# A change to a kernel

A Trainium2 kernel in raw Bass. Each change is traced through the code before it is run; then its result is given, and at the end why.

## The inputs

From the reference program:

~~~python
D_MODEL = 1024
BATCH = 1
SEQ = 512
DEPTH = 2
DEC_BATCH = 1
DEC_SEQ = 1024
PAST_LEN = 128
HEAD_DIM = 64
GRID_W = 64
Q_BLOCK = 128
ROT_DIM = HEAD_DIM // 4
ROPE_THETA = 500000.0
AXIAL_THETA = 10000.0
A_PATTERNS = ((128, 1), (512, 4), (2048, 16))
A_HEADS_PER_GROUP = 4
A_GROUPS = len(A_PATTERNS)
A_WIDTH = A_GROUPS * A_HEADS_PER_GROUP * HEAD_DIM
A_OUT = A_HEADS_PER_GROUP * HEAD_DIM
B_Q_HEADS = 12
B_KV_HEADS = 4
B_Q_WIDTH = B_Q_HEADS * HEAD_DIM
B_KV_WIDTH = B_KV_HEADS * HEAD_DIM
AB_IN = 3 * A_WIDTH + B_Q_WIDTH + 2 * B_KV_WIDTH
AB_OUT = A_OUT + B_Q_WIDTH
C_Q_HEADS = 16
C_KV_HEADS = 4
C_RADIUS = 128
C_Q_WIDTH = C_Q_HEADS * HEAD_DIM
C_KV_WIDTH = C_KV_HEADS * HEAD_DIM
C_IN = C_Q_WIDTH + 2 * C_KV_WIDTH
N_EXPERTS = 16
EXPERT_FF = 1024
CAPACITY_FACTOR = 2
N_EVEN = (DEPTH + 1) // 2
N_ODD = DEPTH // 2
NEG_INF = -1e30
EPS = 1e-6
kernel_name = "hybrid_dilated_axial_sink_ec_encoder"
_drawn_inputs = setup_inputs
def setup_inputs(seed: int = 0) -> dict:
    key = jax.random.key(seed)
    ks = jax.random.split(key, 20)
    f32 = jnp.float32
    def nrm(k, shape, scale):
        return jax.random.normal(k, shape, f32) * scale
    def gain(k, shape):
        return 1.0 + 0.05 * jax.random.normal(k, shape, f32)
    return {
        "x_prompt": nrm(ks[0], (BATCH, SEQ, D_MODEL), 1.0),
        "x_sample": nrm(ks[1], (DEC_BATCH, DEC_SEQ, D_MODEL), 1.0),
        "norm_mix": gain(ks[2], (DEPTH, D_MODEL)),
        "norm_ffn": gain(ks[3], (DEPTH, D_MODEL)),
        "w_in_ab": nrm(ks[4], (N_EVEN, D_MODEL, AB_IN), D_MODEL ** -0.5),
        "qn_a": gain(ks[5], (N_EVEN, A_GROUPS, HEAD_DIM)),
        "kn_a": gain(ks[6], (N_EVEN, A_GROUPS, HEAD_DIM)),
        "qn_b": gain(ks[7], (N_EVEN, HEAD_DIM)),
        "kn_b": gain(ks[8], (N_EVEN, HEAD_DIM)),
        "w_out_ab": nrm(ks[9], (N_EVEN, AB_OUT, D_MODEL), AB_OUT ** -0.5),
        "w_in_c": nrm(ks[10], (N_ODD, D_MODEL, C_IN), D_MODEL ** -0.5),
        "qn_c": gain(ks[11], (N_ODD, HEAD_DIM)),
        "kn_c": gain(ks[12], (N_ODD, HEAD_DIM)),
        "sink_c": nrm(ks[13], (N_ODD, C_Q_HEADS), 0.5),
        "w_out_c": nrm(ks[14], (N_ODD, C_Q_WIDTH, D_MODEL), C_Q_WIDTH ** -0.5),
        "w_router": nrm(ks[15], (DEPTH, D_MODEL, N_EXPERTS), D_MODEL ** -0.5),
        "w_gate": nrm(ks[16], (DEPTH, N_EXPERTS, D_MODEL, EXPERT_FF), D_MODEL ** -0.5),
        "w_up": nrm(ks[17], (DEPTH, N_EXPERTS, D_MODEL, EXPERT_FF), D_MODEL ** -0.5),
        "w_down": nrm(ks[18], (DEPTH, N_EXPERTS, EXPERT_FF, D_MODEL), EXPERT_FF ** -0.5),
    }
def setup_inputs(seed=0):
    import zlib
    import numpy as np
    out = dict(_drawn_inputs(seed))
    spreads = {}
    factors = {'norm_mix': 2.91,
     'qn_a': 5.127,
     'kn_a': 5.827,
     'qn_b': 5.88,
     'kn_b': 5.768,
     'qn_c': 5.93,
     'kn_c': 6.644,
     'sink_c': 8.0}
    for name, (base, spread) in spreads.items():
        noise = np.random.default_rng([zlib.crc32(name.encode()), seed]).standard_normal(out[name].shape)
        drawn = base * np.exp(spread * noise) if base else spread * noise
        out[name] = __import__('jax').numpy.asarray(drawn.astype(out[name].dtype))
    for name, factor in factors.items():
        out[name] = (out[name] * factor).astype(out[name].dtype)
    return out
~~~

## The kernel

This version passes the check below. Parts that the changes do not touch are left out, as marked.

~~~python
from contextlib import ExitStack
import numpy as np
import concourse.bass as bass
from concourse import mybir
F32 = mybir.dt.float32
F32R = mybir.dt.float32r
U32 = mybir.dt.uint32
ALU = mybir.AluOpType
ACT = mybir.ActivationFunctionType
AX = mybir.AxisListType
P = 128
SEQ, DEC_SEQ = 512, 1024
TOK = SEQ + DEC_SEQ
NT = TOK // P
PT = SEQ // P
D = 1024
KD = D // P
HD = 64
GROUPS = 4
B_NQ, C_NQ = 3, 4
A_OUT = 4 * HD
NE, FF = 16, 1024
CAP_P, CAP_S = 2 * SEQ // NE, 2 * DEC_SEQ // NE
CAP = CAP_P + CAP_S
EPS = 1e-6
SCALE = HD ** -0.5
REC = HD + 2
BLK = 4
WQ = 4
STRIDES = {"b": (1, 1), "c": (1, 1), "a1": (1, 1), "a4": (4, 4), "a16": (4, 8)}
# ... lines 31 to 42 left out
    for kind in ("a1", "a4", "a16"):
# ... lines 44 to 55 left out
    own = np.arange(P)[None]
# ... lines 57 to 59 left out
class Phase:
    def __init__(self, nc, state):
        self.nc, self.state = nc, state
        self.mem, self.sems, self.names = ExitStack(), ExitStack(), []
        state["n"] += 1
    def sb(self, name, shape, dt=F32):
        return self.mem.enter_context(self.nc.sbuf_tensor(f"{name}_{self.state['n']}", shape, dt))
    def psum(self, name, shape):
        return self.mem.enter_context(self.nc.psum_tensor(f"{name}_{self.state['n']}", shape, F32))
    def sem(self, name):
        s = self.sems.enter_context(self.nc.semaphore(f"{name}_{self.state['n']}"))
        self.names.append(s)
        return s
    def pool_dma_sem(self, name):
        return self.state["kept"].enter_context(self.nc.semaphore(f"{name}_{self.state['n']}"))
# ... lines 75 to 82 left out
class Chain:
    def __init__(self, eng, sem, base=0):
        self.eng, self.sem, self.base, self.n = eng, sem, base, 0
# ... lines 86 to 102 left out
def pipeline(eng, stages, peel=0):
    deepest = max(lag for _, lag in stages)
    first = min(NT, (max(deepest + 2, peel) + 1) // 2 * 2)
# ... lines 106 to 122 left out
def keys(kind, t):
# ... lines 124 to 130 left out
    first, last = max(start, t - 1), min(end, t + 2)
    base = MASKS["c" if kind == "c" else "a"][0]
    return first, last - first, base + (first - t + 1) * P
def token_rows(rows, t, kind):
    g = t >= PT
    stride, first, n, u = STRIDES[kind][g], SEQ * g, (SEQ, DEC_SEQ)[g], t - PT * g
# ... lines 137 to 145 stand in the diff
        self.units, self.groups = [], []
        for i, kind in enumerate(self.kinds):
            if self.dense:
                for t in range(0, PT, 2):
                    for h in range(self.nq):
                        self.unit(i, [(h, t), (h, t + 1)], True)
                for t in range(PT, NT):
                    for h in range(self.nq):
                        self.unit(i, [(h, t)], True)
            else:
                for t in range(NT):
                    for h in range(0, self.nq, 2):
                        self.unit(i, [(h, t), (h + 1, t)], h == 0)
        self.group_of = {u: g for g, us in enumerate(self.groups) for u in us}
        self.norms = [(i, t) for i in range(self.N) if fresh[i] for t in range(NT)]
        self.norm_of = {(i, t): n for n, (i, t) in enumerate(self.norms)}
        self.events = self.dense_order() if self.dense else self.banded_order()
        self.count_batches()
# ... lines 164 to 183 left out
    def banded_order(self):
        pairs, events, started = self.nq // 2, [], bool(self.norm_of.get((0, 0)) == 0)
# ... lines 186 to 192 stand in the diff
                if 0 <= g:
                    events.append(("R", g * pairs + j))
                if 0 <= g + 1 < self.total:
# ... lines 196 to 209 left out
    def dense_order(self):
        per = len(self.units) // self.N
        prompt = self.nq * PT // 2
        plan = [("P", p) for p in range(PT + 2)] + [("S", 0), ("S", 1)]
        for i in range(self.N):
            us = [("U", i * per + x) for x in range(per)]
            tiles = [("P", i * NT + t) for t in range(PT + 2 if i == 0 else PT, NT)]
            last = i == self.N - 1
# ... lines 218 to 224 left out
            if not last:
                n = len(rest)
                for j in range(PT):
                    where.setdefault(max(5, HELD + 1 + j * (n - HELD - 1 - 4) // (PT - 1)), []).append(("P", (i + 1) * NT + j))
# ... lines 229 to 236 stand in the diff
            nonlocal turned
# ... lines 238 to 240 left out
        for kind, n in plan:
# ... lines 242 to 262 left out
    def count_batches(self):
        self.batch0, self.copies, n_act, n_dve = [0], [], 0, 0
        last_in, self.before = {}, {}
# ... lines 266 to 276 left out
        for e in self.events:
# ... lines 278 to 280 left out
            if e[0] == "R":
                for k in range(len(self.units[e[1]][2])):
                    self.room["R", e[1], k] = len(self.rooms)
                    self.rooms.append(("R", e[1], k))
    def spot(self, u, k):
# ... lines 286 to 292 stand in the diff
    NS = len(steps)
    nq, nkv = steps[0]["nq"], steps[0]["nkv"]
    turns = steps[0]["w"].shape[0] - 1
    nh = nq + nkv
    NC = (nq + 2 * nkv) * HD
    dense, raw_out = name == "b", name == "a"
    KC = 512 if dense else 3 * P
    W = 64 if dense else 16
    S1, R1 = (2, 16) if dense else (1, 8)
    OC = REC if raw_out else HD
    N = turns * NS
    total = N * NT
    KW = KD // WQ
# ... lines 306 to 309 left out
    XH = {"b": 4, "a": 2, "c": 3}[name]
    HC = D // 2
# ... lines 312 to 329 stand in the diff
    mx = ph.sb("mx", [P, 2])
# ... lines 331 to 361 left out
    const_in, ident_in, gn_in = ph.sem("const_in"), ph.sem("ident_in"), ph.sem("gn_in")
    w_in = [ph.sem(f"w_in{x}") for x in range(RING)]
    x_in = [ph.sem(f"x_in{x}") for x in range(XH)]
    x_turned, x_high, x_low = ph.sem("x_turned"), ph.sem("x_high"), ph.sem("x_low")
    x_squared, rt_ready = ph.sem("x_squared"), ph.sem("rt_ready")
    w_high, w_split = ph.sem("w_high"), ph.sem("w_split")
# ... lines 368 to 376 left out
    NCONST = 1 + NS + (masks is not None) + (sink is not None)
# ... lines 378 to 388 stand in the diff
        return psT[:, work.room[key] % 2]
# ... lines 390 to 392 left out
    with nc.Block() as block:
        @block.sync
        def _(sp):
            halves = 2 * len(work.norms)
            def load_x(x):
                if x >= halves:
                    return
                i, t = work.norms[x // 2]
                if x >= XH:
                    sp.wait_ge(x_squared, x - XH + 1)
# ... lines 403 to 425 stand in the diff
            if masks is not None:
                sp.dma_start(maskf[:, :], masks).then_inc(const_in, 16)
            if sink is not None:
                sp.dma_start(sinks[:, :], sink).then_inc(const_in, 16)
# ... lines 430 to 432 left out
            for e in events:
# ... lines 434 to 438 left out
                if e[0] == "V":
                    for p in tile_done(e[1]):
                        s, turn, t = place(p)
                        sp.wait_ge(o_done, e[1] + 1)
                        sp.dma_start(steps[s]["out"](turn, t), osb[:, p % OR].rearrange("p h c -> p (h c)"))\
                          .then_inc(stored[p % OR], 16)
            for x in range(OR):
                sp.wait_ge(stored[x], 16 * (total // OR))
        @block.gpsimd
        def _(pool):
# ... lines 449 to 460 left out
            def head_roots(p):
# ... lines 462 to 466 left out
                pool.tensor_tensor(xg[:, b, :], xr[:, b, :], gains[:, s, :], ALU.mult).then_inc(gained, 1)
# ... lines 468 to 477 left out
                chain.link(pool.tensor_scalar(ms[:, b, :], ss[:, b, :], 1.0 / HD, em[:, steps[s]["order"], t:t + 1],
                                              ALU.mult, ALU.add))
                pool.tensor_tensor(rstd[:, b, :], ms[:, b, :], half[:, :], ALU.pow).then_inc(rstd_ready, 1)
            first = True
            for e in events:
                if e[0] == "N" and e[2] == 1:
                    token_root(e[1])
                if e[0] == "P" and e[2] == 1:
                    if first:
                        pool.wait_ge(const_in, 16 * NCONST)
                        first = False
                    head_roots(e[1])
# ... lines 490 to 498 stand in the diff
                if n >= 2:
                    act.wait_ge(rt_ready, n - 1)
                act.activation(xb[:, x % XH], xb[:, x % XH], ACT.Square, accum_out=ssx[:, n % 2, h:h + 1]).then_inc(x_squared, 1)
            def x_high_part(n, h):
                act.wait_ge(x_turned, 2 * n + h + 1)
                act.copy(hTh[:, h * KD // 2:(h + 1) * KD // 2, tile_cols(work.norms[n][1])],
                         room_of("N", n, h).rearrange("p (k c) -> p k c", c=P)).then_inc(x_high, 1)
            def evacuate(p):
# ... lines 507 to 514 left out
                act.mul(V[:, t, :], psP[:, nh * HD:NC], rt[:, steps[s]["order"], t:t + 1]).then_inc(evacuated, 1)
# ... lines 516 to 520 left out
            def high(p):
                ps = room_of("T", p)
                act.wait_ge(turned, p + 1)
                act.copy(qT[:, 0:2 * pairs, tile_cols(p)].rearrange("p (a b) c -> p a b c", b=2),
                         spread(ps[:, 0:pairs * P].rearrange("p (a c) -> p a c", c=P), 2, 2))
                if single:
                    act.copy(qT[0:HD, nq - 1, tile_cols(p)], ps[0:HD, pairs * P:pairs * P + P])
                act.copy(kT[:, :, 0, tile_cols(p)], ps[:, kblk:TC].rearrange("p (h c) -> p h c", c=P)).then_inc(high_out, 1)
# ... lines 529 to 560 left out
            for e in events:
# ... lines 562 to 576 left out
                if e[0] == "P":
                    exponentials_up_to(scored_units - dense)
                    squares()
# ... lines 580 to 587 stand in the diff
        @block.vector
        def _(dve):
            chain = Chain(dve, dve_order)
            def constants():
                dve.wait_ge(const_in, 16 * NCONST)
                if sink is not None:
# ... lines 594 to 604 stand in the diff
                ks, tc = slice(h * KD // 2, (h + 1) * KD // 2), tile_cols(work.norms[n][1])
                dve.tensor_tensor(hTl[:, ks, tc], room_of("N", n, h).rearrange("p (k c) -> p k c", c=P),
                                  hTh[:, ks, tc].bitcast(F32), ALU.subtract).then_inc(x_low, 1)
# ... lines 608 to 635 left out
            def low(p):
# ... lines 637 to 709 left out
            for e in events:
# ... lines 711 to 734 left out
                if e[0] == "V":
                    output(e[1])
                    if dense:
# ... lines 738 to 744 stand in the diff
                r = work.room[key]
                if r >= 2:
                    kind, n, *k = work.rooms[r - 2]
# ... lines 748 to 753 left out
            def turn_x(n, h):
                x = 2 * n + h
                pe.wait_ge(x_in[x % XH], 16 * (x // XH) + 16)
# ... lines 757 to 760 left out
            def project(p, half):
# ... lines 762 to 764 left out
                n = [work.norm_of[j, t] for j in range(i + 1) if (j, t) in work.norm_of]
                if n:
# ... lines 767 to 776 stand in the diff
                pe.wait_ge(normed, p + 1)
                room_free(("T", p))
                for c in range(0, nq * HD, P):
# ... lines 780 to 839 left out
AFF_ROWS = 112
EARLY = 8
def choose(dve, chain, best, at, aff, rows, columns):
    for c in columns:
        e8 = slice(8 * c, 8 * c + 8)
# ... lines 845 to 860 stand in the diff
    yb = ph.sb("yb", [P, 2, D])
    hb = ph.sb("hb", [P, 2, D])
    sq = ph.sb("sq", [P, D])
    oTh = ph.sb("oTh", [P, 2, KD, P], F32R)
    oTl = ph.sb("oTl", [P, 2, KD, P], F32R)
    hT = ph.sb("hT", [P, KD, P])
    ss, ms, rstd = ph.sb("ss", [P, 1]), ph.sb("ms", [P, 1]), ph.sb("rstd", [P, 1])
    lmax, lsum, lrec = ph.sb("lmax", [P, 1]), ph.sb("lsum", [P, 1]), ph.sb("lrec", [P, 1])
    le, la = ph.sb("le", [P, NE]), ph.sb("la", [P, NE])
    if arec is not None:
        rec = ph.sb("rec", [P, 2, 3, 4, REC])
# ... lines 872 to 875 left out
    ps_t = ph.psum("ps_t", [P, KD, P])
    ps_y = ph.psum("ps_y", [P, D])
# ... lines 878 to 885 stand in the diff
    multiplied, y_ready, squared = ph.sem("multiplied"), ph.sem("y_ready"), ph.sem("squared")
    rstd_ready, h_ready, h_turned, hT_out = ph.sem("rstd_ready"), ph.sem("h_ready"), ph.sem("h_turned"), ph.sem("hT_out")
    routed, lmax_ready, lexp, aff_ready = ph.sem("routed"), ph.sem("lmax_ready"), ph.sem("lexp"), ph.sem("aff_ready")
    a_turned, a_out, cleared = ph.sem("a_turned"), ph.sem("a_out"), ph.sem("cleared")
# ... lines 890 to 899 left out
    def aff_place(n):
        t = ORDER[n]
        row, t = (0, t) if t < PT else (64 + 32 * ((t - PT) // PT), (t - PT) % PT)
        return aff[row:row + NE, t * P:(t + 1) * P]
# ... lines 904 to 911 stand in the diff
                    sp.wait_ge(turned, n - 1)
                if ME:
                    sp.dma_start(rec[:, b].rearrange("p s j c -> p s (j c)"),
                                 arec.rearrange("s (t p) c -> t p s c", p=P)[ORDER[n]]).then_inc(o_in[b], 16)
                for rows, c in o_parts:
                    sp.dma_start(ob[:, b, c:c + rows.shape[1]], tiles(rows)[ORDER[n]]).then_inc(o_in[b], 16)
            def load_x(n):
                b = n % 2
                if n >= 2:
                    sp.wait_ge(y_ready, n - 1)
                sp.dma_start(xb[:, b, :], tiles(x_rows)[ORDER[n]]).then_inc(x_in[b], 16)
            def store(n):
                b = n % 2
                sp.wait_ge(y_ready, n + 1)
                sp.dma_start(tiles(y_rows)[ORDER[n]], yb[:, b, :]).then_inc(y_st[b], 16)
# ... lines 927 to 938 stand in the diff
            load_x(1)
            ph.clear_previous(sp)
# ... lines 941 to 948 left out
            for b in range(2):
                sp.wait_ge(y_st[b], 16 * NT // 2)
                sp.wait_ge(h_st[b], 16 * NT // 2)
        @block.gpsimd
        def _(pool):
            chain = Chain(pool, pool_order)
            chain.link(pool.memset(half[:, :], -0.5))
            for n in range(NT):
                wait_alone(pool, squared, n + 1, tally)
                chain.link(pool.tensor_scalar(ms[:, :], ss[:, :], 1.0 / D, EPS, ALU.mult, ALU.add))
                pool.tensor_tensor(rstd[:, :], ms[:, :], half[:, :], ALU.pow).then_inc(rstd_ready, 1)
# ... lines 960 to 967 stand in the diff
                    if n >= 2:
                        act.wait_ge(multiplied, 2 * (n - 1))
                    act.copy(oTh[:, n % 2], ps_t[:, :, :]).then_inc(oh_out, 1)
# ... lines 971 to 976 left out
                for n in at_step(s, 4):
                    act.wait_ge(lmax_ready, n + 1)
                    act.activation(le[:, :], ps_l[:, 0:NE], ACT.Exp, bias=lmax[:, :], scale=1.0,
                                   accum_out=lsum[:, :]).then_inc(lexp, 1)
                if ME:
# ... lines 982 to 990 stand in the diff
                        act.wait_ge(routed, n)
                    act.copy(hT[:, :, :], ps_h[:, :, :]).then_inc(hT_out, 1)
        @block.vector
        def _(dve):
# ... lines 995 to 997 left out
            def merge_start(n):
# ... lines 999 to 1002 left out
                dve.tensor_tensor(rw[:, :, :], spread(nmin[:, :], 2, 3), nb, ALU.subtract).then_inc(merge_max, 1)
# ... lines 1004 to 1015 left out
            def w_low(q):
# ... lines 1017 to 1022 stand in the diff
                    dve.wait_ge(multiplied, 2 * n + 2)
                    dve.wait_ge(x_in[b], 16 * (n // 2 + 1))
# ... lines 1025 to 1027 left out
                for n in at_step(s, 4):
                    dve.wait_ge(routed, n + 1)
                    dve.tensor_reduce(lmax[:, :], ps_l[:, 0:NE], AX.X, ALU.max, negate=True).then_inc(lmax_ready, 1)
# ... lines 1031 to 1033 left out
                for n in at_step(s, 4):
# ... lines 1035 to 1037 left out
                    if n >= 1:
                        dve.wait_ge(a_turned, n)
                    dve.tensor_scalar(la[:, :], le[:, :], lrec[:, :], None, ALU.mult).then_inc(aff_ready, 1)
                for n in at_step(s, 1):
                    dve.wait_ge(oh_out, n + 1)
                    dve.tensor_tensor(oTl[:, n % 2], ps_t[:, :, :], oTh[:, n % 2].bitcast(F32), ALU.subtract).then_inc(ol_out, 1)
                for n in at_step(s, 3):
                    b = n % 2
                    if n == 0:
                        dve.wait_ge(const_in, 32)
# ... lines 1048 to 1050 left out
                    dve.scalar_tensor_tensor(hb[:, b, :], yb[:, b, :], rstd[:, :], gb[:, :], ALU.mult, ALU.mult)\
                       .then_inc(h_ready, 1)
# ... lines 1053 to 1061 stand in the diff
                        dve.wait_ge(cleared, 2)
                    dve.tensor_copy(aff_place(n), ps_a[0:NE, 0:P]).then_inc(a_out, 1)
                    if n == 2 * PT - 1:
                        dve.wait_ge(a_out, n + 1)
                    if 2 * PT - 1 <= n < 2 * PT + 2:
                        done = 3 * (n - 2 * PT + 1)
                        choose(dve, chain, best, at, aff, slice(64, AFF_ROWS),
# ... lines 1069 to 1075 stand in the diff
                pe.wait_ge(o_in[n % 2], OIN * 16 * (n // 2 + 1))
# ... lines 1077 to 1083 stand in the diff
                if part == 0:
                    pe.wait_ge(ol_out, n + 1)
                    if n >= 1:
                        pe.wait_ge(y_ready, n)
                for k in range(part * KD // 2, (part + 1) * KD // 2):
                    if n == 0 and k % KW == 0:
                        pe.wait_ge(w_split, k // KW + 1)
# ... lines 1091 to 1095 left out
            def turn_h(n):
                pe.wait_ge(h_ready, n + 1)
# ... lines 1098 to 1104 stand in the diff
                    pe.wait_ge(const_in, 32)
                pe.wait_ge(hT_out, n + 1)
# ... lines 1107 to 1110 left out
                ins.then_inc(routed, 1)
            def turn_a(n):
# ... lines 1113 to 1119 stand in the diff
                for n in at_step(s, 2):
                    multiply(n, 0)
# ... lines 1122 to 1130 left out
class TopK:
    def __init__(self, ph, ps, lists, ident, idx, gate):
        n = AFF_ROWS
        self.aff, self.best, self.at = lists
        self.atf = ph.sb("atf", [n, CAP_S])
        self.back, self.backf = ph.sb("back", [n, CAP_S]), ph.sb("backf", [n, CAP_S])
        self.cols, self.late = ph.sb("cols", [P, 4 * n]), ph.sb("late", [P, 3, NE])
        self.ps, self.ident, self.idx, self.gate = ps, ident, idx, gate
        self.order, self.found, self.turned = ph.sem("topk_order"), ph.sem("found"), ph.sem("topk_turned")
        self.chosen = ph.sem("chosen")
    def vector(self, dve):
        best, at, atf, aff = self.best, self.at, self.atf, self.aff
        back, backf, cols, late, n = self.back, self.backf, self.cols, self.late, AFF_ROWS
        first, second = slice(64, 64 + NE), slice(96, 96 + NE)
# ... lines 1145 to 1162 left out
        dve.tensor_tensor(self.idx[:, 32:32 + NE], ib, late[:, 2, :], ALU.add).then_inc(self.chosen, 1)
        dve.wait_ge(self.chosen, 1)
    def tensor(self, pe):
        n = AFF_ROWS
        pe.wait_ge(self.found, 1)
        for k, rows in enumerate((self.best, self.atf, self.back, self.backf)):
            ins = pe.transpose(self.ps[:, k * n:(k + 1) * n], rows[:, :], self.ident[0:n, 0:n])
# ... lines 1170 to 1182 stand in the diff
    xs, xp = ph.sb("xs", [P, D]), ph.sb("xp", [CAP_P, D])
    xT = ph.sb("xT", [P, KD, 2, CAP], F32R)
# ... lines 1185 to 1187 left out
    hT = ph.sb("hT", [P, FF // P, 2 * CAP], F32R)
# ... lines 1189 to 1193 left out
    ps_g = ph.psum("ps_g", [P, 2, 512])
    ps_u = ph.psum("ps_u", [P, 2, 512])
# ... lines 1196 to 1202 stand in the diff
    silu_done, hid_done, h_high, h_low = ph.sem("silu_done"), ph.sem("hid_done"), ph.sem("h_high"), ph.sem("h_low")
    xs_in, xp_in, s_added, p_added = (ph.pool_dma_sem(n) for n in ("xs_in", "xp_in", "s_added", "p_added"))
# ... lines 1205 to 1217 left out
        return ps[:, :, h * CAP:(h + 1) * CAP]
# ... lines 1219 to 1225 stand in the diff
                    w = {"g": w_gate, "u": w_up, "d": w_down}[kind]
# ... lines 1227 to 1232 stand in the diff
                wait_alone(pool, x_turned, n * XB, tally)
                pool.tensor_copy(take_s[:, :], idx[:, bass.ds(e + 32, 1)])
                pool.tensor_copy(take_p[:, :], idx[0:CAP_P, bass.ds(e, 1)]).then_inc(pool_order, 1)
# ... lines 1236 to 1240 left out
            def add(e):
                wait_alone(pool, scaled, NCH * (e + 1) + 1, tally)
                pool.tensor_copy(put_s[:, :], idx[:, bass.ds(e + 32, 1)])
                pool.tensor_copy(put_p[:, :], idx[0:CAP_P, bass.ds(e, 1)]).then_inc(pool_order, 1)
                wait_alone(pool, pool_order, 2 * e + 3 if not isinstance(e, int) else 2 * NE, tally)
# ... lines 1246 to 1267 left out
        def _(act):
            def high(e, j):
                q = e * N + j
                act.wait_ge(w_in[j % RAW], (e * (N // RAW) + j // RAW) * 16 + 16)
                act.wait_ge(used, q + 1)
                act.copy(wh[:, j % SPL], raw[:, j % RAW]).then_inc(w_high, 1)
# ... lines 1274 to 1308 left out
        def _(dve):
# ... lines 1310 to 1327 left out
            def expert(e, last):
                for j, (kind, c) in enumerate(chunks):
# ... lines 1330 to 1334 left out
                    else:
                        total = {"g": gs[:, c % 2], "u": us[:, :, :]}[kind]
# ... lines 1337 to 1363 left out
        def _(pe):
# ... lines 1365 to 1377 left out
            def expert(e, last):
                pe.wait_ge(x_low, e * XB + XB)
                for j, (kind, c) in enumerate(chunks):
# ... lines 1381 to 1383 left out
                    if kind == "d":
                        for k in range(KD):
# ... lines 1386 to 1388 left out
                            high, low, end = wh[:, j % SPL, k], wl[:, j % SPL, k], k == KD - 1
# ... lines 1390 to 1394 left out
                    else:
                        for f in range(FB):
                            for k in range(KD):
# ... lines 1398 to 1400 left out
                                high = lambda: pe.matmul(
# ... lines 1402 to 1409 left out
                    if j == 2 * NCH - 1 and not last:
                        turn_x(e + 1, range(XB - 1))
# ... lines 1412 to 1418 stand in the diff
                expert(e, False)
            expert(NE - 1, True)
    ph.close()
def encoder(nc, a, stop=99):
    dram = lambda name, shape: nc.dram_tensor(name, shape, F32, kind="Internal").ap()
    y_rows, x_rows = a["y"], a["x"]
    h_rows = dram("h_rows", (TOK, D))
    arec = dram("arec", (3, TOK, 4 * REC))
    ob = dram("ob", (TOK, B_NQ * HD * GROUPS))
    oc = dram("oc", (TOK, C_NQ * HD * GROUPS))
    def by_tile(rows, nq):
        return lambda g, t: rows[t * P:(t + 1) * P, g * nq * HD:(g + 1) * nq * HD]
    def by_residue(s, kind):
        return lambda g, t: token_rows(arec[s][:, g * 2 * REC:(g + 1) * 2 * REC], t, kind)
    with ExitStack() as ctx:
# ... lines 1434 to 1469 stand in the diff
    def by_group(w, parts, groups=GROUPS):
        got = []
        for g in range(groups):
            cols = np.concatenate([w[:, c + g * n:c + (g + 1) * n] for c, n in parts], 1)
# ... lines 1474 to 1477 left out
    w_a = np.stack([by_group(w, [(x * aw + s * 4 * HD, 2 * HD) for x in range(3)], 2) for s in range(3)])
    bq, bk = 3 * aw, 3 * aw + 12 * HD
    w_b = by_group(w, [(bq, B_NQ * HD), (bk, HD), (bk + 4 * HD, HD)])
    w_c = by_group(i["w_in_c"][0], [(0, C_NQ * HD), (16 * HD, HD), (20 * HD, HD)])
    def gains(q, k, nq, nkv=1):
# ... lines 1483 to 1505 left out
~~~

## The check

Each version is built for the chip and then run in the instruction-level simulator with its race detector on. The run must end, and the outputs must be finite and agree with the reference within bounds. A version can fail by a data race, a semaphore race, a deadlock, NaN or inf, wrong values, a read of memory that it has not written, or a refusal by the build. The simulator fills memory that was never written with NaN and refuses most reads of bytes that still belong to an earlier tile. The race detector takes semaphore waits and drains, with what follows from them, as order. Queue order serves between TensorE's matmuls and transposes, except in the row-tile case below; on another engine it does not order a compute instruction's write after an earlier compute instruction's read, whatever the distance. It also counts as data races, when nothing orders them, two engines on one PSUM bank and 32-partition quadrant, reads included; two matmuls from different row tiles of one tiling mode into one bank and quadrant; and two Pool instructions in which different Q7 cores both read or both write the same 16 partitions, the cores being counted from each operand's start partition. A wait on an engine's compute instruction covers its earlier compute instructions. Most reads of SBUF or PSUM bytes last written under another tensor's name are refused, padding included.

## Change 1, to the kernel above

~~~diff
--- before.py
+++ after.py
@@ -137,9 +137,11 @@
     r, part = divmod(u, n // stride // P)
     return rows[first:first + n].rearrange("(i r) c -> r i c", r=stride)[r, part * P:(part + 1) * P]
 RING, LAG, HELD = 6, 5, 4
+NC_MAX = 6 * HD
 LEAST = -3.0e38
 class Work:
-    def __init__(self, steps, turns, fresh):
+    def __init__(self, steps, turns, fresh, have, follows):
+        self.have, self.follows = have, follows
         self.kinds = [st["kind"] for st in steps for _ in range(turns)]
         self.N, self.nq = len(self.kinds), steps[0]["nq"]
         self.total, self.dense = self.N * NT, self.kinds[0] == "b"
@@ -186,7 +188,7 @@
         if started:
             events += [("N", 0, 0), ("N", 0, 1), ("W", 0), ("W", 1), ("N", 1, 0), ("N", 1, 1), ("W", 2), ("W", 3)]
         else:
-            events += [("W", q) for q in range(WQ)]
+            events += [("W", q) for q in range(self.have, WQ)]
         for p in range(-1, self.total + LAG):
             g = p - LAG
             for j in range(pairs):
@@ -229,8 +231,10 @@
             for x, unit in enumerate(rest):
                 plan += where.get(x, [])
                 plan.append(unit)
-                if x < 2 and not last:
+                if x < 2 and (self.follows or not last):
                     plan.append(("W", (i + 1) * WQ + x))
+                if x in (4, 5) and self.follows and last:
+                    plan.append(("W", (i + 1) * WQ + x - 2))
         events = [("N", 0, 0), ("N", 0, 1), ("W", 0), ("W", 1), ("N", 1, 0), ("N", 1, 1), ("W", 2), ("W", 3)]
         turned, since = -1, {}
         def turn_up_to(n):
@@ -286,7 +290,8 @@
         if self.dense:
             return (self.batch0[u] + k) % 2, 0
         return u % (self.nq // 2), self.units[u][2][k][0][0] * 3 * P
-def attention_phase(nc, state, name, steps, hT, roots, x_rows, norm_gain, identity, masks, mask0, table, sink=None):
+def attention_phase(nc, state, name, steps, hT, roots, x_rows, norm_gain, identity, masks, mask0, table, sink=None,
+                    ring=None, loaded=None, split=False, follow=None, w_out=None):
     ph = Phase(nc, state)
     hTh, hTl = hT
     rt, em = roots
@@ -312,18 +317,16 @@
     SG = 2 if dense else nq
     order_of = [st["order"] for st in steps for _ in range(turns)]
     fresh = [(order_of[i - 1] if i else None if name != "a" else 0) != order_of[i] for i in range(N)]
-    work = Work(steps, turns, fresh)
+    have = WQ if loaded else 0
+    skip = WQ if split else 0
+    work = Work(steps, turns, fresh, skip, follow is not None)
     units, groups, events, batch0 = work.units, work.groups, work.events, work.batch0
     UT = len(units)
-    wh = ph.sb("wh", [P, RING, KW, NC], F32R)
-    low_at = -(-nc.sbuf_base // 32) * 32
-    wl = ph.sb("wl", [P, RING, KW, NC], F32R)
-    raw = nc.alloc_sbuf_tensor_at(f"raw_{state['n']}", [P, RING, KW, NC], F32, offset=low_at)
+    wh, wl, raw, ident, ring0 = ring["high"], ring["low"], ring["raw"], ring["ident"], ring["first"]
+    own = N * WQ
     gn = ph.sb("gn", [P, KD])
     gains = ph.sb("gains", [P, NS, nh * HD])
     rope = ph.sb("rope", [P, NS, NT, 2, W])
-    identity_sb = ph.sb("ident", [P, P])
-    ident = identity_sb[:, :]
     half = ph.sb("half", [P, nh])
     xb = ph.sb("xb", [P, XH, HC])
     ssx = ph.sb("ssx", [P, 2, 2])
@@ -378,11 +381,17 @@
     def place(p):
         i, t = divmod(p, NT)
         return i // turns, i % turns, t
+    def cols(q):
+        return follow["cols"] if q >= own else NC
+    def spot_of(q):
+        return (ring0 + q) % RING
     def weights(q):
+        if q >= own:
+            return follow["w"].rearrange("p (q k c) -> q p k c", q=WQ, c=cols(q))[q - own]
         i = q // WQ
         return steps[i // turns]["w"][i % turns].rearrange("p (q k c) -> q p k c", q=WQ, c=NC)[q % WQ]
     def raw_quarter(q):
-        return raw[:, q % RING]
+        return raw[:, spot_of(q), :, 0:cols(q)]
     def tile_cols(p):
         return slice(p % NT * P, (p % NT + 1) * P)
     def room_of(*key):
@@ -403,23 +412,26 @@
                 rows = token_rows(x_rows, t, work.kinds[i])
                 sp.dma_start(xb[:, x % XH], rows[:, x % 2 * HC:(x % 2 + 1) * HC]).then_inc(x_in[x % XH], 16)
             def load_w(q):
-                if q >= N * WQ:
+                if q >= own + WQ * (follow is not None):
                     return
                 if q >= RING:
                     i, quarter = divmod(q - RING, WQ)
                     sp.wait_ge(projected, 2 * (i * NT + NT - 1) + quarter // 2 + 1)
-                sp.dma_start(raw_quarter(q), weights(q)).then_inc(w_in[q % RING], 16)
-            sp.dma_start(ident, identity).then_inc(ident_in, 16)
+                sp.dma_start(raw_quarter(q), weights(q)).then_inc(w_in[(q - have) % RING], 16)
+            if name == "b":
+                sp.dma_start(ident, identity).then_inc(ident_in, 16)
             if work.norms[0][0] == 0:
                 load_x(0)
                 load_x(1)
             sp.dma_start(gn[:, :], norm_gain).then_inc(gn_in, 16)
-            load_w(0)
-            load_w(1)
+            if not have:
+                load_w(0)
+                load_w(1)
             for x in range(2 if work.norms[0][0] == 0 else 0, XH):
                 load_x(x)
-            load_w(2)
-            load_w(3)
+            if not have:
+                load_w(2)
+                load_w(3)
             for s, st in enumerate(steps):
                 sp.dma_start(gains[:, s, :], st["gain"]).then_inc(const_in, 16)
             sp.dma_start(rope[:, :, :, :, :], table).then_inc(const_in, 16)
@@ -490,9 +502,12 @@
         @block.scalar
         def _(act):
             def weight_high(q):
-                act.wait_ge(w_in[q % RING], 16 * (q // RING) + 16)
+                if q < have:
+                    act.wait_ge(loaded[q], 16)
+                else:
+                    act.wait_ge(w_in[(q - have) % RING], 16 * ((q - have) // RING) + 16)
                 for k in range(KW):
-                    ins = act.mul(wh[:, q % RING, k], raw_quarter(q)[:, k], gn[:, q % WQ * KW + k:q % WQ * KW + k + 1])
+                    ins = act.mul(wh[:, spot_of(q), k, 0:cols(q)], raw_quarter(q)[:, k], gn[:, q % WQ * KW + k:q % WQ * KW + k + 1])
                 ins.then_inc(w_high, 1)
             def x_square(n, h):
                 x = 2 * n + h
@@ -580,8 +595,11 @@
                     if e[2] == 1:
                         evacuate(e[1])
                         square(e[1])
+                        if w_out is not None and e[1] == total - 1:
+                            for q, arrived in enumerate(w_out["loaded"]):
+                                act.dma_start(ring["w_out"][:, q], w_out["w"][q]).then_inc(arrived, 16)
                 if e[0] == "W":
-                    if e[1] == 0:
+                    if e[1] == skip:
                         act.wait_ge(gn_in, 16)
                     weight_high(e[1])
                     squares()
@@ -594,11 +612,11 @@
                     dve.tensor_scalar(nsink[:, :], sinks[:, :], -1.0, None, ALU.mult).then_inc(sink_ready, 1)
                     dve.wait_ge(sink_ready, 1)
             def weight_low(q):
-                dve.wait_ge(w_high, q + 1)
+                dve.wait_ge(w_high, q - skip + 1)
                 for k in range(KW):
-                    ins = dve.scalar_tensor_tensor(wl[:, q % RING, k], raw_quarter(q)[:, k],
+                    ins = dve.scalar_tensor_tensor(wl[:, spot_of(q), k, 0:cols(q)], raw_quarter(q)[:, k],
                                                    gn[:, q % WQ * KW + k:q % WQ * KW + k + 1],
-                                                   wh[:, q % RING, k].bitcast(F32), ALU.mult, ALU.subtract)
+                                                   wh[:, spot_of(q), k, 0:cols(q)].bitcast(F32), ALU.mult, ALU.subtract)
                 ins.then_inc(w_split, 1)
             def x_low_part(n, h):
                 dve.wait_ge(x_high, 2 * n + h + 1)
@@ -738,7 +756,8 @@
                         tile_up_to(3)
         @block.tensor
         def _(pe):
-            pe.wait_ge(ident_in, 16)
+            if name == "b":
+                pe.wait_ge(ident_in, 16)
             def copied(u, k):
                 pe.wait_ge(pT_act if work.by_act(u, k) else pT_dve, work.copies[batch0[u] + k])
             def room_free(key):
@@ -767,10 +786,10 @@
                     pe.wait_ge(x_low, 2 * n[-1] + half + 1)
                 for k in range(half * KD // 2, (half + 1) * KD // 2):
                     q = i * WQ + k // KW
-                    if t == 0 and k % KW == 0:
-                        pe.wait_ge(w_split, q + 1)
+                    if t == 0 and k % KW == 0 and q >= skip:
+                        pe.wait_ge(w_split, q - skip + 1)
                     ins = exact3(pe, psP[:, 0:NC], (hTh[:, k, tile_cols(p)], hTl[:, k, tile_cols(p)]),
-                                 (wh[:, q % RING, k % KW, :], wl[:, q % RING, k % KW, :]), k == 0, k == KD - 1)
+                                 (wh[:, spot_of(q), k % KW, 0:NC], wl[:, spot_of(q), k % KW, 0:NC]), k == 0, k == KD - 1)
                 ins.then_inc(projected, 1)
             def turn(p):
                 b, ps = p % 2, room_of("T", p)
@@ -845,16 +864,15 @@
         chain.link(dve.max(best[rows, e8], aff[rows, :]))
         dve.max_index(at[rows, e8], best[rows, e8], aff[rows, :])
         chain.link(dve.match_replace(aff[rows, :], best[rows, e8], aff[rows, :], -1.0))
-def output_phase(nc, state, o_parts, arec, w_out, x_rows, gain, w_router, identity, y_rows, h_rows, lists):
+def output_phase(nc, state, o_parts, arec, x_rows, gain, w_router, ring, loaded, y_rows, h_rows, lists):
     ph = Phase(nc, state)
     aff, best, at = lists
     KW = KD // WQ
-    wraw = ph.sb("wraw", [P, WQ, KW, D])
+    wraw, ident = ring["w_out"], ring["ident"]
     wh = ph.sb("wh", [P, KD, D], F32R)
     wl = ph.sb("wl", [P, KD, D], F32R)
     wr = ph.sb("wr", [P, KD, NE])
     gb = ph.sb("gb", [P, D])
-    ident = ph.sb("ident", [P, P])
     half = ph.sb("half", [P, 1])
     ob = ph.sb("ob", [P, 2, D])
     xb = ph.sb("xb", [P, 2, D])
@@ -878,8 +896,7 @@
     ps_h = ph.psum("ps_h", [P, KD, P])
     ps_l = ph.psum("ps_l", [P, 512])
     ps_a = ph.psum("ps_a", [P, 512])
-    ident_in, const_in, w_split, high_w = ph.sem("ident_in"), ph.sem("const_in"), ph.sem("w_split"), ph.sem("high_w")
-    w_in = [ph.sem(f"w_in{q}") for q in range(WQ)]
+    const_in, w_split, high_w = ph.sem("const_in"), ph.sem("w_split"), ph.sem("high_w")
     o_in, x_in = [ph.sem("o_in0"), ph.sem("o_in1")], [ph.sem("x_in0"), ph.sem("x_in1")]
     merge_max, merge_exp, merged = ph.sem("merge_max"), ph.sem("merge_exp"), ph.sem("merged")
     turned, oh_out, ol_out = ph.sem("turned"), ph.sem("oh_out"), ph.sem("ol_out")
@@ -904,8 +921,6 @@
     with nc.Block() as block:
         @block.sync
         def _(sp):
-            def load_w(q):
-                sp.dma_start(wraw[:, q], w_out.rearrange("(q k p) n -> q p k n", q=WQ, p=P)[q]).then_inc(w_in[q], 16)
             def load_o(n):
                 b = n % 2
                 if n >= 2:
@@ -927,12 +942,7 @@
                 sp.wait_ge(h_ready, n + 1)
                 sp.dma_start(tiles(h_rows)[ORDER[n]], hb[:, b, :]).then_inc(h_st[b], 16)
             load_o(0)
-            sp.dma_start(ident[:, :], identity).then_inc(ident_in, 16)
-            load_w(0)
-            load_w(1)
             load_o(1)
-            load_w(2)
-            load_w(3)
             sp.dma_start(wr[:, :, :], w_router.rearrange("(k p) e -> p k e", p=P)).then_inc(const_in, 16)
             sp.dma_start(gb[:, :], gain).then_inc(const_in, 16)
             load_x(0)
@@ -960,8 +970,10 @@
         @block.scalar
         def _(act):
             def w_high(q):
-                act.wait_ge(w_in[q], 16)
+                act.wait_ge(loaded[q], 16)
                 act.copy(wh[:, q * KW:(q + 1) * KW, :], wraw[:, q]).then_inc(high_w, 1)
+            w_high(0)
+            w_high(1)
             for s in range(STEPS):
                 for n in at_step(s, 1):
                     act.wait_ge(turned, n + 1)
@@ -982,9 +994,9 @@
                     for n in at_step(s, 0):
                         act.wait_ge(merge_max, n + 1)
                         act.activation(re[:, :, :], rw[:, :, :], ACT.Exp).then_inc(merge_exp, 1)
-                if s < 2:
-                    w_high(2 * s)
-                    w_high(2 * s + 1)
+                if s == 1:
+                    w_high(2)
+                    w_high(3)
                 for n in at_step(s, 3):
                     act.wait_ge(h_turned, n + 1)
                     if n >= 1:
@@ -1017,6 +1029,7 @@
                 ks = slice(q * KW, (q + 1) * KW)
                 dve.wait_ge(high_w, q + 1)
                 dve.tensor_tensor(wl[:, ks, :], wraw[:, q], wh[:, ks, :].bitcast(F32), ALU.subtract).then_inc(w_split, 1)
+            w_low(0)
             for s in range(STEPS):
                 for n in at_step(s, 3):
                     b = n % 2
@@ -1053,9 +1066,11 @@
                 if ME:
                     for n in at_step(s, 0):
                         merge_end(n)
-                if s < 2:
-                    w_low(2 * s)
-                    w_low(2 * s + 1)
+                if s == 0:
+                    w_low(1)
+                if s == 1:
+                    w_low(2)
+                    w_low(3)
                 for n in at_step(s, 4):
                     dve.wait_ge(a_turned, n + 1)
                     if n == 0:
@@ -1069,7 +1084,6 @@
                                range(EARLY + done, EARLY + min(done + 3, EARLY)))
         @block.tensor
         def _(pe):
-            pe.wait_ge(ident_in, 16)
             def turn_o(n):
                 if ME:
                     pe.wait_ge(merged, n + 1)
@@ -1077,7 +1091,7 @@
                 if n >= 1:
                     pe.wait_ge(ol_out, n)
                 for k in range(KD):
-                    ins = pe.transpose(ps_t[:, k, :], ob[:, n % 2, k * P:(k + 1) * P], ident[:, :])
+                    ins = pe.transpose(ps_t[:, k, :], ob[:, n % 2, k * P:(k + 1) * P], ident)
                 ins.then_inc(turned, 1)
             def multiply(n, part):
                 b = n % 2
@@ -1098,7 +1112,7 @@
                 if n >= 1:
                     pe.wait_ge(hT_out, n)
                 for k in range(KD):
-                    ins = pe.transpose(ps_h[:, k, :], hb[:, n % 2, k * P:(k + 1) * P], ident[:, :])
+                    ins = pe.transpose(ps_h[:, k, :], hb[:, n % 2, k * P:(k + 1) * P], ident)
                 ins.then_inc(h_turned, 1)
             def route(n):
                 if n == 0:
@@ -1113,7 +1127,7 @@
                 pe.wait_ge(aff_ready, n + 1)
                 if n >= 1:
                     pe.wait_ge(a_out, n)
-                pe.transpose(ps_a[0:NE, 0:P], la[:, :], ident[:, :]).then_inc(a_turned, 1)
+                pe.transpose(ps_a[0:NE, 0:P], la[:, :], ident).then_inc(a_turned, 1)
             for s in range(STEPS):
                 for n in at_step(s, 1):
                     turn_o(n)
@@ -1170,13 +1184,12 @@
         ins.then_inc(self.turned, 1)
         pe.wait_ge(self.chosen, 1)
 RAW, SPL, LOOK, FC = 6, 4, 3, 256
-def expert_phase(nc, state, w_gate, w_up, w_down, identity, lists, idx, gate, h_rows, y_rows):
+def expert_phase(nc, state, w_gate, w_up, w_down, ident, follow, lists, idx, gate, h_rows, y_rows):
     ph = Phase(nc, state)
     NCH = FF // FC
     FB = FC // P
     chunks = [x for c in range(NCH) for x in (("g", c), ("u", c))] + [("d", c) for c in range(NCH)]
     N = len(chunks)
-    ident = ph.sb("ident", [P, P])
     raw = ph.sb("raw", [P, RAW, KD, FC])
     wh = ph.sb("wh", [P, SPL, KD, FC], F32R)
     wl = ph.sb("wl", [P, SPL, KD, FC], F32R)
@@ -1196,7 +1209,6 @@
     ps_y = ph.psum("ps_y", [P, 2, 512])
     ps_t = ph.psum("ps_t", [P, 2, 512])
     topk = TopK(ph, ps_t[:, 0, :], lists, ident, idx, gate)
-    const_in = ph.sem("const_in")
     w_in = [ph.sem(f"w_in{s}") for s in range(RAW)]
     w_high, w_low, used = ph.sem("w_high"), ph.sem("w_low"), ph.sem("used")
     second_out, summed, added = ph.sem("second_out"), ph.sem("summed"), ph.sem("added")
@@ -1219,7 +1231,6 @@
     with nc.Block() as block:
         @block.sync
         def _(sp):
-            sp.dma_start(ident[:, :], identity).then_inc(const_in, 16)
             ph.clear_previous(sp)
             with sp.Fori(0, NE) as e:
                 for j, (kind, c) in enumerate(chunks):
@@ -1227,6 +1238,8 @@
                     sp.wait_ge(w_low, e * N + j + 1)
                     sp.dma_start(raw[:, j % RAW], w[e].rearrange("(k p) f -> p k f", p=P)[:, :, c * FC:(c + 1) * FC])\
                       .then_inc(w_in[j % RAW], 16)
+            for to, source, arrived in follow:
+                sp.dma_start(to, source).then_inc(arrived, 16)
         @block.gpsimd
         def _(pool):
             def gather(e, n):
@@ -1412,7 +1425,6 @@
                     if j == 2 * NCH and not last:
                         turn_x(e + 1, [XB - 1])
             pe.sem_inc(used, SPL)
-            pe.wait_ge(const_in, 16)
             topk.tensor(pe)
             turn_x(0)
             with pe.Fori(0, NE - 1) as e:
@@ -1434,36 +1446,51 @@
         state = {"n": 0, "old": [], "stack": None, "kept": ctx}
         idx = ctx.enter_context(nc.sbuf_tensor("idx", [P, 64], U32))
         gate = ctx.enter_context(nc.sbuf_tensor("gate", [P, 64], F32))
-        def moe(layer, o_parts, rec, w_out, x_in):
+        ident = ctx.enter_context(nc.sbuf_tensor("ident", [P, P], F32))
+        low_at = -(-nc.sbuf_base // 32) * 32
+        low = ctx.enter_context(nc.sbuf_tensor("ring_low", [P, RING, KD // WQ, NC_MAX], F32R))
+        raw = nc.alloc_sbuf_tensor_at("ring_raw", [P, RING, KD // WQ, NC_MAX], F32, offset=low_at)
+        w_raw = nc.alloc_sbuf_tensor_at("w_out_raw", [P, WQ, KD // WQ, D], F32, offset=low_at)
+        arrivals = {n: [ctx.enter_context(nc.semaphore(f"{n}{q}")) for q in range(WQ)] for n in ("ab_out", "c_out", "c_in")}
+        kept = dict(low=low, raw=raw, w_out=w_raw, ident=ident[:, :])
+        def out_weights(w, name):
+            return dict(w=w.rearrange("(q k p) n -> q p k n", q=WQ, p=P), loaded=arrivals[name])
+        def moe(layer, o_parts, rec, loaded, x_in, follow=()):
             with nc.sbuf_tensor(f"aff{layer}", [AFF_ROWS, SEQ], F32) as aff, \
                     nc.sbuf_tensor(f"best{layer}", [AFF_ROWS, CAP_S], F32) as best, \
                     nc.sbuf_tensor(f"at{layer}", [AFF_ROWS, CAP_S], U32) as at:
                 lists = (aff[:, :], best[:, :], at[:, :])
-                output_phase(nc, state, o_parts, rec, w_out, x_in, a["gain_ffn"][layer], a["w_router"][layer],
-                             a["identity"], y_rows, h_rows, lists)
-                if stop > 1 or layer:
-                    expert_phase(nc, state, a["w_gate"][layer], a["w_up"][layer], a["w_down"][layer], a["identity"],
-                                 lists, idx[:, :], gate[:, :], h_rows, y_rows)
+                output_phase(nc, state, o_parts, rec, x_in, a["gain_ffn"][layer], a["w_router"][layer],
+                             kept, loaded, y_rows, h_rows, lists)
+                expert_phase(nc, state, a["w_gate"][layer], a["w_up"][layer], a["w_down"][layer], kept["ident"], follow,
+                             lists, idx[:, :], gate[:, :], h_rows, y_rows)
         rt = ctx.enter_context(nc.sbuf_tensor("rt", [P, 3, NT], F32))
         em = ctx.enter_context(nc.sbuf_tensor("em", [P, 3, NT], F32))
         roots = (rt, em)
-        with nc.sbuf_tensor("hTh", [P, KD, TOK], F32R) as hTh, nc.sbuf_tensor("hTl", [P, KD, TOK], F32R) as hTl:
-            attention_phase(nc, state, "b",
-                            [dict(kind="b", nq=B_NQ, nkv=1, order=0, w=a["w_b"], gain=a["gain_b"], out=by_tile(ob, B_NQ))],
-                            (hTh, hTl), roots, x_rows, a["gain_mix"][0], a["identity"], None, 0, a["rope_axial"])
-            attention_phase(nc, state, "a",
-                            [dict(kind=k, nq=2, nkv=2, order=s, w=a["w_a"][s], gain=a["gain_a"][s], out=by_residue(s, k))
-                             for s, k in enumerate(("a1", "a4", "a16"))],
-                            (hTh, hTl), roots, x_rows, a["gain_mix"][0], a["identity"], a["masks"][:, 3 * P:], 3 * P, a["rope_a"])
-        moe(0, [(ob, A_OUT)], arec, a["w_out_ab"], x_rows)
-        if stop <= 2:
-            return
-        with nc.sbuf_tensor("hTh1", [P, KD, TOK], F32R) as hTh, nc.sbuf_tensor("hTl1", [P, KD, TOK], F32R) as hTl:
-            attention_phase(nc, state, "c",
-                            [dict(kind="c", nq=C_NQ, nkv=1, order=0, w=a["w_c"], gain=a["gain_c"], out=by_tile(oc, C_NQ))],
-                            (hTh, hTl), roots, y_rows, a["gain_mix"][1], a["identity"], a["masks"][:, 0:3 * P], 0, a["rope_c"],
-                            a["sink"])
-        moe(1, [(oc, 0)], None, a["w_out_c"], y_rows)
+        high = lambda layer: nc.sbuf_tensor(f"ring_high{layer}", [P, RING, KD // WQ, NC_MAX], F32R)
+        with high(0) as wh:
+            with nc.sbuf_tensor("hTh", [P, KD, TOK], F32R) as hTh, nc.sbuf_tensor("hTl", [P, KD, TOK], F32R) as hTl:
+                attention_phase(nc, state, "b",
+                                [dict(kind="b", nq=B_NQ, nkv=1, order=0, w=a["w_b"], gain=a["gain_b"], out=by_tile(ob, B_NQ))],
+                                (hTh, hTl), roots, x_rows, a["gain_mix"][0], a["identity"], None, 0, a["rope_axial"],
+                                ring=dict(kept, high=wh, first=0), follow=dict(w=a["w_a"][0][0], cols=6 * HD))
+                attention_phase(nc, state, "a",
+                                [dict(kind=k, nq=2, nkv=2, order=s, w=a["w_a"][s], gain=a["gain_a"][s], out=by_residue(s, k))
+                                 for s, k in enumerate(("a1", "a4", "a16"))],
+                                (hTh, hTl), roots, x_rows, a["gain_mix"][0], a["identity"], a["masks"][:, 3 * P:], 3 * P,
+                                a["rope_a"], ring=dict(kept, high=wh, first=GROUPS * WQ), loaded=arrivals["c_in"], split=True,
+                                w_out=out_weights(a["w_out_ab"], "ab_out"))
+        c_first = a["w_c"][0].rearrange("p (q k c) -> q p k c", q=WQ, c=6 * HD)
+        moe(0, [(ob, A_OUT)], arec, arrivals["ab_out"], x_rows,
+            [(raw[:, q], c_first[q], arrivals["c_in"][q]) for q in range(WQ)])
+        with high(1) as wh:
+            with nc.sbuf_tensor("hTh1", [P, KD, TOK], F32R) as hTh, nc.sbuf_tensor("hTl1", [P, KD, TOK], F32R) as hTl:
+                attention_phase(nc, state, "c",
+                                [dict(kind="c", nq=C_NQ, nkv=1, order=0, w=a["w_c"], gain=a["gain_c"], out=by_tile(oc, C_NQ))],
+                                (hTh, hTl), roots, y_rows, a["gain_mix"][1], a["identity"], a["masks"][:, 0:3 * P], 0, a["rope_c"],
+                                a["sink"], ring=dict(kept, high=wh, first=0), loaded=arrivals["c_in"],
+                                w_out=out_weights(a["w_out_c"], "c_out"))
+        moe(1, [(oc, 0)], None, arrivals["c_out"], y_rows)
 def lay_out(i):
     def rows(x):
         return np.ascontiguousarray(np.broadcast_to(x, (P, x.shape[-1])))
~~~

### Trace

1. Hunks in order.
- `Work` takes `have` and `follows`. The banded start emits `W` from `have` to `WQ`, and the dense plan adds `W` for the next phase.
- `attention_phase` uses shared `ring_high`, `ring_low`, `ring_raw` and `ident`, with new helpers `cols`, `spot_of` and `own`.
- The sync engine skips loads 0..3 when `have` is set, and `w_in` is indexed by `(q - have) % RING`.
- Act, DVE and PE index the ring by `spot_of(q)`; Act shifts its `w_in` waits by `have`, DVE and PE shift theirs by `skip`. The Act queue issues the output weights after the last `P`.
- `output_phase` reads `ring["w_out"]`, drops its own loads, and moves `w_high` and `w_low` earlier.
- `expert_phase` drops the `ident` load and preloads C weights after its loop.
- `encoder` allocates `ident`, `ring_low`, `ring_raw`, `w_out_raw` and twelve arrival semaphores.

2. Are the first four A quarters where B left them? B has four turns, as `first=GROUPS * WQ` assumes, so `own = 16`. Following quarters 16..19 use `(0 + q) % 6`, giving slots 4, 5, 0, 1. A has `ring0 = 16` and q = 0..3, giving 16..19 mod 6, the same slots. B uses `gain_mix[0]` and A uses `gain_mix[0]`. The widths are 5·64 = 320 for B's own, 384 for the follow and 384 for A. `cols(q)` bounds each access, and `NC_MAX` = 384 holds them all. The slots match.

3. Is a B slot overwritten while PE reads it? `load_w(16)` waits through q - 6 = 10: i = 2, quarter 2, value 2·35 + 1 + 1 = 72. `load_w(18)` looks at 12: i = 3, quarter 0, value 2·47 + 0 + 1 = 95, the first half of tile 47. `load_w(19)` has quarter 1 and the same value. Each wait covers the slot's former reader.

4. Could these loads block the sync queue for ever? The plan adds `W` 16 and 17 at x = 0, 1, and 18, 19 at x = 4, 5 (`x - 2` gives 2 and 3). For earlier turns the next turn's prompt tiles start no earlier than x = 5, `HELD + 1`. The position of tile 47 and the sync lines that issue later loads are left out, so this stays a possible weak point and no cycle is shown.

5. Do A's counts work without loads 0..3? `banded_order` emits `range(4, 4)`, so nothing. The first `W` is 4 and Act waits `gn_in` at `e[1] == skip`. Quarter 4 waits `w_in[0] >= 16`, quarter 9 waits `w_in[5] >= 16`, and quarter 10 waits `w_in[0] >= 32`. The sync engine increments those same indices. Load 10 waits for quarter 4's PE readers, so two loads on one semaphore are never in flight together. DVE waits `w_high >= q - 4 + 1` and PE waits `w_split >= q - 4 + 1`; quarter 4 is the first increment of each. For t = 0, i = 0, PE has no wait, and B's DVE writes lie before the phase boundary. A's quarters 4 and 5 go to slots 2 and 3, last used by B's quarters 14 and 15, also before that boundary.

6. C has `have = 4`, `skip = 0`. Act takes quarters 0..3 with `act.wait_ge(loaded[q], 16)`. Each `c_in` semaphore gets its 16 once, in the layer-0 expert phase. A receives the same list only as a truth value, because it emits no `W` below 4. `raw[:, q]` for q 0..3 equals C's slots with `first=0`. Quarter 4 uses `w_in[0]` at 16. The full 2·384 columns are written and read under `ring_raw`, so the name check holds.

7. Raw and low alias. Act reads raw, DVE waits for it, then DVE reads raw k and writes low k at the same bytes in one instruction. Both tensors have shape [128, 6, 2, 384] at one offset, so each element overwrites only itself.

8. Is `ident` ready in every phase? B's PE waits `ident_in`, and all later uses are on PE under the same name "ident". `TopK` slices `ident` as before. This closes at `if name == "b": pe.wait_ge(ident_in, 16)`.

9. The output weights go out in A after `evacuate(total - 1)`. That function reads the projection result, so PE has finished both rings. PE had waited `w_split`, which covers DVE's low writes, which had waited Act. The low bytes are free. `ab_out[q]` gets 16 and output's Act waits 16; DVE follows through `high_w`. PE's `w_split` order stays 1..4, since DVE emits 0, 1, 2, 3. The DMA is a plain Act-queue copy, which the Trainium skill allows (HWDGE). `c_out` has the same shape with its own semaphores.

10. Does `w_out_raw` fit over the ring? `ring_low` takes 6·2·384·4 = 18,432 bytes per partition. `w_out_raw` takes 4·2·1024·4 = 32,768. It passes the end of `ring_low` by 14,336 bytes. The next allocations are `rt` and `em`, 144 bytes each, then `ring_high0`. If the allocator keeps its base at the end of `ring_low`, quarter 2 (bytes 16,384..24,575) covers `em` while Pool's `head_roots(total - 1)` may still read it, a data race. The output phase's `wh` would then also lie under quarters 2 and 3.

11. Which holds depends on whether `alloc_sbuf_tensor_at` moves `nc.sbuf_base` past its own end. The largest tensor is allocated last of the three, before `rt`, `em` and the rings, which suits an allocator that does. The earlier code used equal sizes, so it shows neither. If the base moves, the whole 32,768 bytes are reserved and step 10 closes. If not, step 10 is the first fault.

12. Expert preload. `raw[:, q]` is written after the expert loop, and the output phase's readers of `w_out_raw` lie in the earlier block. C's `ring_high1` is a fresh allocation, and Act and DVE write it for quarters 0..3 before PE waits `w_split`. No stale high slot is read.

13. Space. B's rings grow by 6·2·64·4·2 = 6,144 bytes, and the reserved tail may add 14,336. The total cannot be formed from the printed lines. The output phase's larger buffers sum near 163 KiB with the raw weights counted, which leaves room in about 208 KiB.

14. Weighing. Slots, counts, arrivals and names all close. The riskiest new access is the Act-queue write of `w_out_raw` beyond `ring_low`, which is safe only if the placed allocation reserves its end; the printed lines do not settle that. Its failure would be a data race on `em`. The semaphore order of that DMA closes at Act's last evacuation. The forecast is a narrow pass, with the race as the main alternative.

Verdict before the run: it passes the check (chance of passing: 54 in 100).

### Result

The version failed with a data race.

~~~text
RaceCondition: Single-core race (core 0)
WRITE(w_out_raw_50) without proper synchronization with prior op READ(em) which is Pool instruction #841, but this WRITE is only synchronized with Pool instructions through #837. The current op is SDMA packets on HWDGE queue of Activation (qActDynamicHW) engines 0,1,2,3,4,5,6,7,8,9,10,11,12,13,14,15 (#2 on engine 0).
Prior Instruction I-11632 :  PL TensorScalarPtr out=[dt.float32@ms_2_set:[[8, 128], [1, 4]]] in=[dt.float32@ss_2_set:[[8, 128], [1, 4]], 0.015625, dt.float32@em_set+34:[[36, 128], [1, 1]]] op0=AluOpType.mult reverse0=False op1=AluOpType.add reverse1=False apply_transpose=False is_tensor_scalar_addr=False is_scalar_tensor_tensor=False is_tensor_tensor_scan=False negate_second_output=False  update:S[pool_order_2]++1
Current Instruction I-13193 : ACT DMACopy out=[dt.float32@w_out_raw_50_set+4096:[[8192, 128], [1024, 2], [1, 1024]]] in=[dt.float32@in_w_out_ab_set+524288:[[1024, 128], [131072, 2], [1, 1024]]] queue=qActDynamicHW mode=Copy oob_is_err=True cce_op=AluOpType.bypass single_packet=False ant_dge_precooked=True  update:S[ab_out2]+=16
~~~

## Trying a fix

Step 10 found this fault. The current write, `w_out_raw_50+4096` with `ab_out2`, is quarter 2, bytes 16,384 to 24,575, past `ring_low`'s 18,432. Pool #841 is the `em_set+34` read; the write is ordered only after #837. `alloc_sbuf_tensor_at` reserved no tail, as step 11 feared.

~~~diff
--- before.py
+++ after.py
@@ -1448,4 +1448,6 @@
         gate = ctx.enter_context(nc.sbuf_tensor("gate", [P, 64], F32))
         ident = ctx.enter_context(nc.sbuf_tensor("ident", [P, P], F32))
+        rt = ctx.enter_context(nc.sbuf_tensor("rt", [P, 3, NT], F32))
+        em = ctx.enter_context(nc.sbuf_tensor("em", [P, 3, NT], F32))
         low_at = -(-nc.sbuf_base // 32) * 32
         low = ctx.enter_context(nc.sbuf_tensor("ring_low", [P, RING, KD // WQ, NC_MAX], F32R))
@@ -1457,5 +1459,6 @@
             return dict(w=w.rearrange("(q k p) n -> q p k n", q=WQ, p=P), loaded=arrivals[name])
         def moe(layer, o_parts, rec, loaded, x_in, follow=()):
-            with nc.sbuf_tensor(f"aff{layer}", [AFF_ROWS, SEQ], F32) as aff, \
+            with nc.sbuf_tensor(f"w_out_rest{layer}", [P, KD * D - RING * (KD // WQ) * NC_MAX], F32), \
+                    nc.sbuf_tensor(f"aff{layer}", [AFF_ROWS, SEQ], F32) as aff, \
                     nc.sbuf_tensor(f"best{layer}", [AFF_ROWS, CAP_S], F32) as best, \
                     nc.sbuf_tensor(f"at{layer}", [AFF_ROWS, CAP_S], U32) as at:
@@ -1465,6 +1468,4 @@
                 expert_phase(nc, state, a["w_gate"][layer], a["w_up"][layer], a["w_down"][layer], kept["ident"], follow,
                              lists, idx[:, :], gate[:, :], h_rows, y_rows)
-        rt = ctx.enter_context(nc.sbuf_tensor("rt", [P, 3, NT], F32))
-        em = ctx.enter_context(nc.sbuf_tensor("em", [P, 3, NT], F32))
         roots = (rt, em)
         high = lambda layer: nc.sbuf_tensor(f"ring_high{layer}", [P, RING, KD // WQ, NC_MAX], F32R)
~~~

With `rt` and `em` below `low_at`, the tail of 14,336 bytes falls inside `ring_high`, whose 18,432 bytes have had their last PE and DVE reads before the last evacuation. In `moe`, `w_out_rest` keeps `aff`, `best`, `at` and the output phase's `wh` off the tail. The attention phases grow by nothing. The expert phase carries 14,336 bytes more, and its left-out buffers may overflow. Another fault in the new phase order may have been hidden. Chance of passing: 77 in 100.

The patched version was refused by the build.

~~~text
AssertionError: ran out of SBUF while allocating tensor cols_4 (dt.float32[128, 448]); need 1792B, have 384B (base=228960, top=229344)
  line 1468, in moe: expert_phase(nc, state, a["w_gate"][layer], a["w_up"][layer], a["w_down"][layer], kept["ident"], follow,
  line 1211, in expert_phase: topk = TopK(ph, ps_t[:, 0, :], lists, ident, idx, gate)
  line 1151, in __init__: self.cols, self.late = ph.sb("cols", [P, 4 * n]), ph.sb("late", [P, 3, NE])
  line 66, in sb: return self.mem.enter_context(self.nc.sbuf_tensor(f"{name}_{self.state['n']}", shape, dt))
~~~

### A second try, on top of the first

The first cause was not contradicted, and no race was tested. The patch fell short on space. `w_out_rest` costs 14,336 bytes per partition through the expert phase too, because `aff`, `best` and `at` lie above it in both phases. The message gives base 228,960 and top 229,344, so 384 bytes remain. `cols` needs 1,792 and `late` another 192, 1,984 together, so 1,600 are missing. The repair has to give at least that back to the expert phase without uncovering the tail during the output phase. The output phase's block has ended before the expert phase writes, so the tail is idle there. `xs` and `xp` take D * 4 = 4,096 bytes each and fit in it, at `low_at` + 18,432 and 4,096 above. The preload writes only `raw[:, 0]` to `raw[:, 3]`, bytes 0 to 12,287, below them. The attention phases and the output phase keep their layout.

~~~diff
--- before.py
+++ after.py
@@ -1194,5 +1194,6 @@
     wh = ph.sb("wh", [P, SPL, KD, FC], F32R)
     wl = ph.sb("wl", [P, SPL, KD, FC], F32R)
-    xs, xp = ph.sb("xs", [P, D]), ph.sb("xp", [CAP_P, D])
+    xs = nc.alloc_sbuf_tensor_at(f"xs_{state['n']}", [P, D], F32, offset=state["tail"])
+    xp = nc.alloc_sbuf_tensor_at(f"xp_{state['n']}", [CAP_P, D], F32, offset=state["tail"] + 4 * D)
     xT = ph.sb("xT", [P, KD, 2, CAP], F32R)
     second = ph.sb("second", [P, 2, FB, CAP])
@@ -1454,4 +1455,5 @@
         raw = nc.alloc_sbuf_tensor_at("ring_raw", [P, RING, KD // WQ, NC_MAX], F32, offset=low_at)
         w_raw = nc.alloc_sbuf_tensor_at("w_out_raw", [P, WQ, KD // WQ, D], F32, offset=low_at)
+        state["tail"] = low_at + RING * (KD // WQ) * NC_MAX * 4
         arrivals = {n: [ctx.enter_context(nc.semaphore(f"{n}{q}")) for q in range(WQ)] for n in ("ab_out", "c_out", "c_in")}
         kept = dict(low=low, raw=raw, w_out=w_raw, ident=ident[:, :])
~~~

At `cols` the base falls by 8,192 to 220,768; with `cols` and `late` it reaches 222,752, below 229,344. `xs` and `xp` use 8,192 of the tail's 14,336 bytes and touch neither the lists nor the preload. Their handles stay whole tensors, so left-out uses should hold. The first version's build already fitted the attention phases, and they do not grow. The main risk is a race or deadlock in the later phases, which no run has reached yet. Chance of passing: 80 in 100.

The patched version passed the check.

The pass shows that `cols` and `late` now fit and that the later phases hold with `xs` and `xp` in the tail; no chip ran it. The patch cures the race by placement, with no wait added, and keeps the early load of the output weights. It gives up 14,336 bytes of stack in the expert phase, of which `xs` and `xp` reuse 8,192. That the left-out uses take the new handles was a guess; the build and the run bear it out.

## Why change 1 failed

The deciding rule is the message's: a DMA write needs an order after the earlier read of the same bytes, whatever the tensors' names, and Act's waits gave none for that Pool read. Before the change the weights went into the output phase's own `wraw`, which the allocator reserved, in a later phase.

A chip could be harmed too: nothing orders the DMA after Pool's read. In the output phase `wh` would also start near byte 21,792 of the weights, so `w_high(0)` would overwrite parts of quarters 2 and 3 before they are read (from the layout; not run).

The trace in hindsight. Step 10 had the fault. Step 11 then let it go with "suits an allocator that does", reading the order of the allocations as evidence of a reservation, and step 14 forecast a pass on that. The printed code leaned the other way. The placed tensor is given `offset=low_at` over bytes another tensor already holds, and neither old nor new code puts it on an `ExitStack` or in a `with`, as it does every printed `sbuf_tensor`. A reservation would have no visible release. No printed line gave the extra 14,336 bytes an owner.

Step 10 named tile `total - 1`; the message's offset of 34 = 2·12 + 10 gives tile 10 of order 2, which in the last turn is `total - 2`. No printed wait orders the read for `total - 1` before the DMA either. Step 12 has Act and DVE write `ring_high1`; only Act writes it, and DVE reads it and writes `ring_low`. Step 14's "closes at Act's last evacuation" holds for the ring's bytes only, not for `em`, which Pool reads.

Step 10's second fault, the output `wh` under quarters 2 and 3, is real by the layout and absent from the patched version through `w_out_rest`. Step 13's sum near 163 KiB holds on recount, and change 1 was built. The expert phase, which that step did not weigh, ran short only with the first try's added 14,336 bytes. The slot and semaphore counts of steps 2, 3 and 5 hold on recount.

To carry over. When a tensor placed at a chosen offset becomes larger than the tensor that reserves those bytes, list every other allocation that overlaps its span in each phase. Find what orders its DMA after the last reads and writes of their bytes, on every engine, Pool included, and what orders their next writes after its own last read.
